# A change to a kernel

A Trainium2 kernel in raw Bass. Each change is traced through the code before it is run; then its result is given, and at the end why.

## The inputs

From the reference program:

~~~python
D_MODEL = 1024
BATCH = 1
SEQ = 128
DEPTH = 4
DEC_BATCH = 1
DEC_SEQ = 128
PAST_LEN = 128
GRID_W = 64
N_MIXERS = 3
N_A = (DEPTH + 2) // 3
N_B = (DEPTH + 1) // 3
N_C = DEPTH // 3
NORM_EPS = 1e-6
D_FF = 256 * ((8 * D_MODEL // 3 + 255) // 256)
FFN_CONV = 3
ML_D_IN = 2 * D_MODEL
ML_HEADS = 4
ML_DK = ML_D_IN // (2 * ML_HEADS)
ML_DV = ML_D_IN // ML_HEADS
ML_CONV = 3
ML_CHUNK = 128
HEAD_DIM = 64
SWA_HEADS = D_MODEL // HEAD_DIM
SWA_KV = SWA_HEADS // 4
SWA_WINDOW = 128
Q_BLOCK = 128
ROPE_BASE = 10000.0
NA_HEADS = D_MODEL // HEAD_DIM
NA_KH = 8
NA_KW = 16
NEG_INF = -1e30
kernel_name = 'hybrid_mlstm_swa_natten_diffusion_step'
~~~

The reference program's inputs, by name, type and shape:

~~~text
x_prompt: float32 [1, 128, 1024]
x_sample: float32 [1, 128, 1024]
state_mlstm_C: float32 [1, 2, 2, 4, 256, 512]
state_mlstm_n: float32 [1, 2, 2, 4, 256]
state_mlstm_m: float32 [1, 2, 2, 4]
cache_swa_k: float32 [1, 1, 4, 128, 64]
cache_swa_v: float32 [1, 1, 4, 128, 64]
cache_na_k: float32 [1, 1, 16, 128, 64]
cache_na_v: float32 [1, 1, 16, 128, 64]
c: float32 [1, 1024]
c_ctx: float32 [1024]
ada_w: float32 [4, 1024, 6144]
ada_b: float32 [4, 6144]
norm_w: float32 [4, 2, 1024]
final_norm_w: float32 [1024]
ffn_w_up: float32 [4, 1024, 5632]
ffn_conv_w: float32 [4, 3, 5632]
ffn_conv_b: float32 [4, 5632]
ffn_w_down: float32 [4, 2816, 1024]
ml_w_up: float32 [2, 1024, 4096]
ml_conv_w: float32 [2, 3, 2048]
ml_conv_b: float32 [2, 2048]
ml_w_qk: float32 [2, 2048, 2048]
ml_w_v: float32 [2, 2048, 2048]
ml_w_gate: float32 [2, 2048, 16]
ml_b_gate: float32 [2, 16]
ml_norm_w: float32 [2, 2048]
ml_skip: float32 [2, 2048]
ml_w_down: float32 [2, 2048, 1024]
swa_w_qkv: float32 [1, 1024, 1536]
swa_sink: float32 [1, 16]
swa_w_o: float32 [1, 1024, 1024]
na_w_qkv: float32 [1, 1024, 3072]
na_rpb: float32 [1, 16, 15, 31]
na_w_o: float32 [1, 1024, 1024]
~~~

## The kernel

This version passes the check below. Parts that the changes do not touch are left out, as marked.

~~~python
import numpy as np
import concourse.bass as bass
import concourse.mybir as mybir
F32 = mybir.dt.float32
F32R = mybir.dt.float32r
ALU = mybir.AluOpType
ACT = mybir.ActivationFunctionType
AX_X = mybir.AxisListType.X
P = 128
D = 1024
DEPTH = 4
T = 128
NS = 2
TOK = NS * T
KD = D // P
# ... lines 16 to 20 left out
MH = 4
DK = DIN // (2 * MH)
DV = DIN // MH
HD = 64
NH = D // HD
# ... lines 26 to 44 left out
COL = {}
# ... lines 46 to 120 left out
def unit(u, nk):
    if nk == KD and u < 4 * nk:
        half, rest = divmod(u, 2 * nk)
        pair, rest = divmod(rest, nk)
        return pair, half * nk // 2 + rest // 2, rest % 2
    pair, rest = divmod(u, 2 * nk)
# ... lines 127 to 129 left out
def units(w, t):
    out = []
    for u in range(16 * t, 16 * t + 16):
        pair, k, rest = unit(u, w.shape[0] // P)
# ... lines 134 to 136 left out
def host_tile(tile, w):
    kind, i = tile[0], tile[1]
    j = ML_INDEX.get(i, 0)
    if kind == "ada":
        p, k = divmod(tile[2], ADA_PHASE)
        rows = w["ada_w"][i][k * P:(k + 1) * P]
# ... lines 143 to 167 left out
HEAD_ORDER = [4 * g + p // 2 + 2 * (p % 2) for g in range(NH // 4) for p in range(4)]
# ... lines 169 to 176 left out
    def put(name, a, rows=P):
# ... lines 178 to 230 left out
def build(nc, io):
    base = (nc.sbuf_base + 63) // 64 * 64
    KB = 1024
    def sb(name, cols, dt, at, rows=P):
# ... lines 235 to 269 left out
    RB = sb("RB", 2 * TOK, F32, rW)
    RBW = sb("RBW", T, F32, rW + 2 * KB)
# ... lines 272 to 277 left out
    vrow = sb("vrow", NS * D, F32, rA + 16 * KB)
# ... lines 279 to 282 left out
    cache = sb("cache", 2 * D, F32, rB + 20 * KB)
    Ea = [sb("Ea0", 4 * T, F32, rA + 24 * KB), sb("Ea1", 4 * TOK, F32, rB + 28 * KB)]
    Sa = sb("Sa", 4 * TOK, F32, rX)
    PTa = [sb("PTa0", 4 * T, F32, rT + 8 * KB), sb("PTa1", 4 * TOK, F32, rX + 4 * KB)]
    O_hi = sb("O_hi", KD * TOK, F32R, rW)
    O_lo = sb("O_lo", KD * TOK, F32R, rA)
# ... lines 289 to 291 left out
    at = 192 * KB
    def small_sb(name, cols, dt=F32, rows=P):
        nonlocal at
        t = sb(name, cols, dt, at, rows)
# ... lines 296 to 317 left out
    last_e = small_sb("last_e", 2 * MH)
# ... lines 319 to 321 left out
    sums = small_sb("sums", 4)
# ... lines 323 to 326 left out
    ps = [nc.alloc_psum_tensor(f"ps{b}", [P, 512], F32) for b in range(8)]
    ACC, UP, ADA_PS, MISC = ps[0:4], ps[4:6], ps[6], ps[7]
    SCORES = (UP[1], MISC)
    def sc(name, k=0, n=1, rows=P, r0=0):
        return small[r0:r0 + rows, COL[name] + k:COL[name] + k + n]
    ident = small[:, COL["ident"]:COL["ident"] + P]
    def v3(ap, b):
        return ap.rearrange("p (a b) -> p a b", b=b)
    names = """raw0 raw1 raw2 raw3 hi_done lo_done half_used
# ... lines 336 to 346 left out
        s_mm nm_done exp_done esink_in esink_done rsum_done pn_done pt_mm pt_a pt_d o_mm o_hi o_lo
        yt_mm yrow_a yrow_d y_landed""".split()
    S = {n: nc.alloc_semaphore(n) for n in names}
# ... lines 350 to 363 left out
    def split_lo(dve, n):
# ... lines 365 to 367 left out
        for h in range(2):
            m = 2 * n + h
            dve.wait_ge(S["hi_done"], m + 1)
            dve.tensor_tensor(spl_lo[m % SPL][:, :], raw[r % RAW][:, h * HALF:(h + 1) * HALF],
                              spl_hi[m % SPL][:, :].bitcast(F32), ALU.subtract).then_inc(S["lo_done"], 1)
    def tile_used(eng, n):
        eng.wait_ge(S["half_used"], 2 * n + 2)
    def pair_used(eng, n0, nk, pair):
        eng.wait_ge(S["half_used"], 2 * n0 + -(-pair_end(pair, nk) // 8))
    def ends_pair(nk, t):
        return [p for p in range(4) if -(-pair_end(p, nk) // 16) == t + 1]
# ... lines 379 to 394 stand in the diff
        def __call__(self, ins):
            ins.then_inc(self.sem, 1)
            self.n += 1
        def wait(self):
            self.eng.wait_ge(self.sem, self.n)
    with nc.Block() as block:
        @block.sync
# ... lines 402 to 412 left out
        def _(pe):
            def weights_stationary(n, chunk, k0, bank, first, last, norm=None):
                for h in range(2):
                    m = 2 * n + h
                    pe.wait_ge(S["lo_done"], m + 1)
                    if norm is not None:
                        pe.wait_ge(S["h_done"], 4 * norm + 2 * h + 2)
                    for b in range(2):
                        for k in range(4):
                            c = slice(k * 256 + b * P, k * 256 + b * P + P)
# ... lines 423 to 427 left out
                            pe.matmul(out, w_hi, x_hi, start=st, stop=False, skip_group_check=True)
                            pe.matmul(out, w_hi, x_lo, start=False, stop=False, skip_group_check=True)
                            mm = pe.matmul(out, w_lo, x_hi, start=False, stop=en, skip_group_check=True)
                    mm.then_inc(S["half_used"], 1)
            def rows_stationary(n, chunk, first, last):
                for h in range(2):
                    m = 2 * n + h
                    pe.wait_ge(S["lo_done"], m + 1)
                    for s in range(NS):
                        a_hi, a_lo = chunk(h, s)
                        for a, parts in ((a_hi, (spl_hi, spl_lo)), (a_lo, (spl_hi,))):
                            for w in parts:
                                for c in range(2):
                                    st = first and h == 0 and a is a_hi and w is spl_hi
                                    en = last and h == 1 and a is a_lo
                                    mm = pe.matmul(ACC[2 * s + c][:, :], a, w[m % SPL][:, c * 512:(c + 1) * 512], start=st,
                                                   stop=en, skip_group_check=True)
                    mm.then_inc(S["half_used"], 1)
            def half_rows(tile, banks, h_base=None):
                t = tile[-1]
                for h in range(2):
                    m = 2 * INDEX[tile] + h
                    pe.wait_ge(S["lo_done"], m + 1)
                    if h_base is not None:
                        pe.wait_ge(S["h_done"], h_base + 2 * t + h + 1)
                    for k in range(2):
                        for s in range(NS):
                            a_hi, a_lo = both(H_hi, H_lo)(4 * t + 2 * h + k, s)
                            for a, w in ((a_hi, spl_hi), (a_hi, spl_lo), (a_lo, spl_hi)):
                                mm = pe.matmul(banks[s][:, :], a, w[m % SPL][:, k * 512:(k + 1) * 512],
                                               start=t == h == k == 0 and a is a_hi and w is spl_hi,
                                               stop=t == h == k == 1 and a is a_lo, skip_group_check=True)
                    mm.then_inc(S["half_used"], 1)
            def project(n0, t, nk, chunk, ready=None, halves=(0, 1)):
                for h in halves:
                    m = 2 * (n0 + t) + h
                    pe.wait_ge(S["lo_done"], m + 1)
                    if ready is not None:
                        ready(2 * t + h)
                    for c in range(8):
                        pair, k, o = unit(16 * t + 8 * h + c, nk)
                        w_hi, w_lo = (w[m % SPL][:, c * P:(c + 1) * P] for w in (spl_hi, spl_lo))
                        x_hi, x_lo = chunk(k)
                        out = ACC[pair][:, o * TOK:(o + 1) * TOK]
                        st, en = k == 0 and o == 0, k == nk - 1 and o == 1
                        pe.matmul(out, w_hi, x_hi, start=st, stop=False, skip_group_check=True)
                        pe.matmul(out, w_hi, x_lo, start=False, stop=False, skip_group_check=True)
                        mm = pe.matmul(out, w_lo, x_hi, start=False, stop=en, skip_group_check=True)
                    mm.then_inc(S["half_used"], 1)
            def ada(i, g):
# ... lines 478 to 482 left out
                for j in range(4):
                    mm = pe.matmul(ADA_PS[32 * j:32 * j + ADA_M, 0:ADA_N], cond_wide[:, k * ADA_M:(k + 1) * ADA_M],
                                   raw[r % RAW][:, j * ADA_N:(j + 1) * ADA_N], start=k == 0, stop=k == ADA_PHASE - 1,
                                   skip_group_check=True)
# ... lines 487 to 492 left out
            def mod_rows(i, phase):
                pe.wait_ge(S["modb_done"], 3 * i + phase + 1)
                for b in range(4):
                    mm = pe.transpose(ADA_PS[:, b * P:(b + 1) * P], mod_b[:, b * P:(b + 1) * P], ident)
                mm.then_inc(S["modT_mm"], 1)
            def col(t, k, s=None):
                o = k * TOK + (0 if s is None else s * T)
                return t[:, o:o + (TOK if s is None else T)]
            def both(hi, lo):
                return lambda k, s=None: (col(hi, k, s), col(lo, k, s))
            def squares(q, pair):
                pe.wait_ge(S["sq_done"], 4 * q + pair + 1)
                for c in range(2):
                    for s in range(NS):
                        mm = pe.matmul(MISC[:, s:s + 1], sq[pair % 2][:, c * TOK + s * T:c * TOK + (s + 1) * T], sc("ones"),
                                       start=pair == 0 and c == 0 and s == 0, stop=pair == 3 and c == 1,
                                       skip_group_check=True)
                mm.then_inc(S["ssq_mm"], 1)
            def norm(q):
# ... lines 512 to 517 left out
                pe.matmul(MISC[:, TOK:2 * TOK], sc("ones").to_broadcast([P, P]), diag[:, :], start=True, stop=True,
                          skip_group_check=True).then_inc(S["rbc_mm"], 1)
                fill(after)
            def mlstm(i):
                j = ML_INDEX[i]
                n0 = INDEX["ml_x", i, 0]
                for t in range(8):
                    pe.wait_ge(S["conv_done"], 8 * j + t + 1)
                    weights_stationary(n0 + t, both(H_hi, H_lo), 0, UP[t % 2], True, True,
# ... lines 527 to 530 left out
                for k in range(KI):
                    w_hi, w_lo = wg_hi[:, 16 * k:16 * k + 16], wg_lo[:, 16 * k:16 * k + 16]
                    a_hi, a_lo = both(A_hi, A_lo)(k)
                    pe.matmul(MISC[0:16, 0:TOK], w_hi, a_hi, start=k == 0, stop=False)
                    pe.matmul(MISC[0:16, 0:TOK], w_hi, a_lo, start=False, stop=False)
                    mm = pe.matmul(MISC[0:16, 0:TOK], w_lo, a_hi, start=False, stop=k == KI - 1)
                mm.then_inc(S["gates_mm"], 1)
                n0 = INDEX["ml_qk", i, 0, 0]
                for t in range(16):
                    if t % 2 == 0:
                        pe.wait_ge(S["qk_evac"], 8 * j + t // 2 + 1)
                    weights_stationary(n0 + t, both(B_hi, B_lo), 8 * (t % 2), UP[(t // 2) % 2], t % 2 == 0, t % 2 == 1)
# ... lines 543 to 545 left out
                for b in range(2):
                    for hs in range(4 * b, 4 * b + 4):
                        h, s = hs // 2, hs % 2
                        for c in range(2):
                            mm = pe.matmul(ACC[b][:, (hs % 4) * T:(hs % 4 + 1) * T], col(K, 2 * h + c, s),
                                           col(Q, 2 * h + c, s), start=hs % 4 == 0 and c == 0, stop=c == 1,
                                           skip_group_check=True)
                    mm.then_inc(S["st_mm"], 1)
                for b in range(2):
                    for c in range(4):
                        mm = pe.transpose(ACC[2 + b][:, c * P:(c + 1) * P], col(K, 4 * b + c, 0), ident)
                    mm.then_inc(S["st_mm"], 1)
                pe.wait_ge(S["row_dve"], ROW_DVE * j + ROW_C)
                for s in range(NS):
                    mm = pe.transpose(MISC[:, 36 * s:36 * s + 36], gc[0:36, s * T:(s + 1) * T], ident[0:36, 0:36])
# ... lines 561 to 581 left out
                def gate_z(t):
                    pe.wait_ge(S["z_silu"], 8 * j + t + 1)
                    weights_stationary(INDEX["ml_z", i, t], both(H_hi, H_lo), 0, UP[t % 2], True, True)
                for h in range(MH):
# ... lines 586 to 605 left out
                for t in range(8):
                    project(n0, t, KI, both(A_hi, A_lo), ready)
                    if t == 2:
                        pe.wait_ge(S["n_evac"], MH * (j + 1))
                    if t in (3, 5):
                        squares(2 * i + 1, (t - 3) // 2)
            def state_rows(j, h):
                q = 4 * j + h
                if h == 0:
                    pe.wait_ge(S["row_dve"], ROW_DVE * (j + 1))
                    pe.wait_ge(S["row_act"], ROW_ACT * (j + 1))
                else:
# ... lines 618 to 630 stand in the diff
                pe.wait_ge(S["em_done"], 2 * q + 2)
                pe.wait_ge(S["p_done"], q + 1)
                pe.wait_ge(S["qs_done"], q + 1)
                pe.matmul(UP[0][:, :], sc("ones").to_broadcast([P, P]), Pw[h % 2][:, :], start=True, stop=False,
                          skip_group_check=True)
                for d in range(2):
                    for c in range(2):
                        o = 16 * j + (4 * d + h) * 2 + c
                        mm = pe.matmul(UP[0][:, (2 * d + 1) * T:(2 * d + 2) * T],
                                       sc("n0", o).to_broadcast([P, P]), state_queries(h, d)[:, c, :],
                                       start=False, stop=d == 1 and c == 1, skip_group_check=True)
                mm.then_inc(S["den_mm"], 1)
            def values(i, j, h):
# ... lines 644 to 647 left out
                pe.matmul(ACC[1][:, :], PT[:, h * TOK + T:(h + 1) * TOK], v[:, DIN + h * DV:DIN + (h + 1) * DV],
                          start=True, stop=False, skip_group_check=True)
                pe.wait_ge(S["qs_lo_done"], q + 1)
                for d in range(2):
                    m = 2 * n + d
                    pe.wait_ge(S["lo_done"], m + 1)
                    for c in range(2):
                        o = slice((2 * c + d) * T, (2 * c + d + 1) * T)
                        for a, w in ((qs_hi, spl_hi), (qs_hi, spl_lo), (qs_lo, spl_hi)):
                            mm = pe.matmul(ACC[1][:, :], a[:, o], w[m % SPL][:, c * DV:(c + 1) * DV], start=False,
                                           stop=d == 1 and c == 1 and a is qs_lo, skip_group_check=True)
                    mm.then_inc(S["half_used"], 1)
            def state(j, h):
# ... lines 661 to 672 left out
                for d in range(2):
                    mm = pe.matmul(MISC[0:1, d * DK:(d + 1) * DK], last_e[:, 2 * h + d:2 * h + d + 1],
                                   knat[:, h * DK:(h + 1) * DK], start=d == 0, stop=d == 1, skip_group_check=True)
                mm.then_inc(S["n_mm"], 1)
            def head_rows(j, h):
# ... lines 678 to 680 left out
                for f in range(4):
                    for s in range(NS):
                        o = ((f % 2) * 2 + s) * T
                        mm = pe.transpose(ACC[2 + f // 2][:, o:o + T], hn[:, s * DV + f * P:s * DV + (f + 1) * P], ident)
                mm.then_inc(S["ht_mm"], 1)
            def attention(i):
                a = i - 1
                nb = 4 if a == 0 else 8
                A, B = (ACC[0], ACC[1]), (UP[1], MISC)
                o0 = INDEX["o", i, 0]
                def attended(k):
                    o = o_column(k)
                    return O_hi[:, o:o + TOK], O_lo[:, o:o + TOK]
                def queries(hh, banks, rows, roped=None):
                    pe.wait_ge(S["row_a"], rows)
                    pe.wait_ge(S["row_d"], rows)
                    if roped:
                        pe.wait_ge(S["roped"], roped)
                    for b in range(2):
                        for p in range(4):
                            pr, s = 4 * hh + 2 * b + p // 2, p % 2
                            mm = pe.transpose(banks[b][:, p * T:(p + 1) * T],
                                              qrow[:, s * D + pr * P:s * D + (pr + 1) * P], ident)
                        mm.then_inc(S["tq_mm"], 1)
                def keys(hh):
                    for b, bank in enumerate((ACC[2], ACC[3], UP[0])):
                        for p in range(4):
                            blk, src = divmod(12 * hh + 4 * b + p, 3)
                            rows = cache[:, blk * P:(blk + 1) * P] if src == 2 else \
                                krow[:, src * nb * P + blk * P:src * nb * P + (blk + 1) * P]
                            mm = pe.transpose(bank[:, p * T:(p + 1) * T], rows, ident)
                        mm.then_inc(S["tk_mm"], 1)
                def scores(u):
# ... lines 714 to 718 left out
                    for p in range(4):
                        hd = HEAD_ORDER[4 * g + p]
                        r0 = HD * (hd % 2)
                        blk = hd // 4 if a == 0 else hd // 2
                        q_ = qT[r0:r0 + HD, (hd // 2) * TOK + s * T:(hd // 2) * TOK + (s + 1) * T]
                        mm = pe.matmul(SCORES[p // 2][:, (p % 2) * width:(p % 2 + 1) * width], q_,
                                       kT[r0:r0 + HD, blk * 3 * T + s * T:blk * 3 * T + s * T + width],
                                       start=p % 2 == 0, stop=p % 2 == 1, skip_group_check=True)
                    mm.then_inc(S["s_mm"], 1)
                def weights(u):
# ... lines 729 to 735 left out
                    for b in range(1 + s):
                        for p in range(4):
                            o = (4 * b + p) * T
                            mm = pe.transpose(ACC[2 + b][:, p * T:(p + 1) * T], Ea[s][:, o:o + T], ident)
                    mm.then_inc(S["pt_mm"], 1)
                def values(u):
                    g, s = u // 2, u % 2
                    w = 8 * a + u
                    pe.wait_ge(S["pt_a"], w + 1)
# ... lines 745 to 764 stand in the diff
                        half_rows(("kv", i, t), A, 8 * i)
                    for t in range(2):
                        half_rows(("q", i, 0, t), B)
                    pe.wait_ge(S["roped"], 1)
                    pe.wait_ge(S["cache_landed"], 16)
                    keys(0)
# ... lines 771 to 817 left out
                else:
# ... lines 819 to 854 left out
                    pe.wait_ge(S["row_a"], 7)
                    pe.wait_ge(S["row_d"], 7)
                    half_rows(("qkv", i, 2, 1, 0), A)
                    pe.wait_ge(S["pt_a"], 8 * a + 4)
                    pe.wait_ge(S["pt_d"], 4 * a + 2)
                    queries(1, (ACC[2], ACC[3]), 7)
                    values(3)
# ... lines 862 to 868 stand in the diff
                    pe.wait_ge(S["tk_d"], 3)
                    scores(4)
                    pe.wait_ge(S["row_a"], 8)
                    pe.wait_ge(S["row_d"], 8)
                    output_half(0)
                    mod_rows(i, 1)
                    scores(5)
# ... lines 876 to 882 left out
                    scores(7)
                    fill(2)
                    weights(6)
                    values(5)
                    fill(2)
                    weights(7)
                    values(6)
# ... lines 890 to 896 stand in the diff
                        mod_rows(i, 2)
                    elif t == 2:
                        squares(2 * i + 1, 0)
                        squares(2 * i + 1, 1)
            def ffn(i):
                n0 = INDEX["ffn_up", i, 0]
                for j in range(NJ):
                    k = NJ * i + j
                    g_bank, v_bank = (ACC[2], ACC[3]) if j % 2 else (UP[0], UP[1])
# ... lines 906 to 937 left out
            for g in range(4):
                pe.wait_ge(S["hm_done"], 4 * 2 * DEPTH + g + 1)
                for s in range(NS):
                    for c in range(2):
                        k = 2 * g + c
                        mm = pe.transpose(ACC[g][:, s * TOK + c * P:s * TOK + (c + 1) * P],
                                          yT[:, k * TOK + s * T:k * TOK + (s + 1) * T], ident)
                mm.then_inc(S["yt_mm"], 1)
        @block.scalar
        def _(act):
            def copy(out, in_, sem, scale=1.0):
                act.activation(out, in_, ACT.Copy, scale=scale).then_inc(S[sem], 1)
            def square(q, pair):
                if q == 0:
                    act.wait_ge(S["x_loaded"], 16)
                else:
                    act.wait_ge(S["x_done"], 4 * q - 4 + pair + 1)
                if 4 * q + pair >= 2:
                    act.wait_ge(S["ssq_mm"], 4 * q + pair - 1)
                act.activation(sq[pair % 2][:, :], x[:, pair * 512:(pair + 1) * 512], ACT.Square
                               ).then_inc(S["sq_done"], 1)
            def norm(q):
                for g in range(4):
                    act.wait_ge(S["hf_done"], 4 * q + g + 1)
                    copy(H_hi[:, g * 512:(g + 1) * 512], hf[g % 2][:, :], "hhi_done")
            def project(n0, count, nk, q, begin=0):
                for t in range(begin, count):
                    split_hi(act, n0 + t + 1)
                    for pair in ends_pair(nk, t - 1):
                        square(q, pair)
# ... lines 968 to 973 left out
            def mlstm(i):
# ... lines 975 to 977 left out
                def silu_hi(t):
# ... lines 979 to 983 left out
                    copy(part(B_hi, t), ow[t % 2][:, :], "xc_hi")
                for t in range(8):
                    split_hi(act, n0 + t + 1)
                    tile_used(act, n0 + t)
                    copy(part(A_hi, t), UP[t % 2][:, :], "xm_hi")
                    for b in range(2):
                        w = COL["ml_conv_w"] + (3 * j + 1) * KI + 2 * t + b
                        c = COL["ml_conv_b"] + j * KI + 2 * t + b
                        act.activation(t1[t % 2][:, b * TOK:(b + 1) * TOK], UP[t % 2][:, b * TOK:(b + 1) * TOK],
# ... lines 993 to 998 left out
                copy(wg_hi[:, :], wg_raw[:, :], "wg_hi_done")
                n0 = INDEX["ml_qk", i, 0, 0]
                for g in range(4):
                    split_hi(act, n0 + 2 * g + 1)
                    if g == 0:
                        act.wait_ge(S["gates_mm"], j + 1)
                        act.activation(g16[0:16, :], MISC[0:16, 0:TOK], ACT.Identity,
                                       bias=sc("b_gate", j, rows=16)).then_inc(S["g16_done"], 1)
# ... lines 1007 to 1016 left out
                    if g == 3:
                        act.wait_ge(S["row_dve"], ROW_DVE * j + ROW_G)
                        act.activation(RBW[0:36, :], RB[0:36, T:TOK], ACT.Exp,
                                       bias=sc("m0", j, rows=36)).then_inc(S["row_act"], 1)
# ... lines 1021 to 1030 left out
                for d in range(2):
                    act.dma_start(io["new_m"][0, j, d:d + 1, :].rearrange("a h -> h a"),
                                  m_out[32 * d:32 * d + MH, :]).then_inc(S["m_landed"], 16)
                for half in range(2):
# ... lines 1035 to 1040 left out
                    for c in range(2):
                        copy(v[:, half * 1024 + c * 512:half * 1024 + (c + 1) * 512], ACC[c][:, :], "v_evac_a")
                def z_silu(t):
                    tile_used(act, INDEX["ml_z", i, t])
                    act.wait_ge(S["z_mul"], 8 * j + t + 1)
                    act.activation(t1[t % 2][:, :], UP[t % 2][:, :], ACT.Silu).then_inc(S["z_silu"], 1)
                def z_hi(t):
                    act.wait_ge(S["z_mul"], 2 + 8 * j + t + 1)
                    copy(part(A_hi, t), part(XCS, t), "z_hi")
                act.wait_ge(S["pt_done"], 4 * (j + 1))
                act.wait_ge(S["qs2_done"], 4 * (j + 1))
                for h in range(MH):
# ... lines 1053 to 1066 left out
            def exps(j, h):
# ... lines 1068 to 1075 left out
                for d in range(2):
                    act.activation(Em[h % 2][:, d * TOK:(d + 1) * TOK], UP[d][:, TOK:2 * TOK],
                                   ACT.Exp).then_inc(S["em_done"], 1)
                act.wait_ge(S["e_done"], 5 * q + 4)
                copy(last_e[:, 2 * h:2 * h + 2], E[h % 2][:, T - 1:TOK + 1:TOK - T + 1], "e_done")
            def head(i, j, h):
# ... lines 1082 to 1085 left out
                copy(qs_hi[:, :], Q[:, 2 * h * TOK:(2 * h + 2) * TOK], "qs_hi_done")
# ... lines 1087 to 1095 left out
                for e in range(4):
                    act.wait_ge(S["cn_mm"], 4 * q + e + 1)
                    copy(c_stage[:, e * DV:(e + 1) * DV], ACC[2 + e % 2][:, :], "cn_evac")
                act.wait_ge(S["cn_evac"], 4 * q + 4)
                for d in range(2):
                    act.dma_start(io["new_C"][0, j, d, h].rearrange("(c p) v -> p c v", p=P),
                                  v3(c_stage[:, d * HALF:(d + 1) * HALF], DV)).then_inc(S["c_landed"], 16)
# ... lines 1103 to 1105 left out
                copy(n_out[0:1, :], MISC[0:1, :], "n_evac")
# ... lines 1107 to 1109 left out
            def attention(i):
                a = i - 1
                nb = 4 if a == 0 else 8
                name = "swa" if a == 0 else "na"
                act.dma_start(cache[:, 0:2 * nb * P], io[name + "_cache"]).then_inc(S["cache_landed"], 16)
# ... lines 1115 to 1118 left out
                def rows(t, hh, bank):
                    copy(t[:, hh * 512:(hh + 1) * 512], bank[:, :], "row_a")
                def queries(hh, bank):
                    act.wait_ge(S["tq_mm"], 4 * a + 2 * hh + 1)
                    copy(qT[:, 2 * hh * 512:(2 * hh + 1) * 512], bank[:, :], "tq_a")
                def keys(hh):
                    for b, bank in ((0, ACC[2]), (2, UP[0])):
                        act.wait_ge(S["tk_mm"], 3 * (a + hh) + b + 1)
                        copy(kT[:, (3 * hh + b) * 512:(3 * hh + b + 1) * 512], bank[:, :], "tk_a")
# ... lines 1128 to 1130 left out
                def exps(u):
# ... lines 1132 to 1135 left out
                    for k in range(4):
                        if a == 1 and s == 1:
                            src, scale = Sa[:, k * width:(k + 1) * width], 1.0
                        else:
                            src, scale = SCORES[k // 2][:, (k % 2) * width:(k % 2 + 1) * width], HD ** -0.5
                        act.activation(Ea[s][:, k * width:(k + 1) * width], src, ACT.Exp, bias=nm[:, k:k + 1],
                                       scale=scale, accum_out=sums[:, k:k + 1]).then_inc(S["exp_done"], 1)
                    if a == 0:
                        act.wait_ge(S["esink_in"], w + 1)
                        act.activation(esink[:, :], esink[:, :], ACT.Exp).then_inc(S["esink_done"], 1)
                def weights(u):
                    w = 8 * a + u
                    act.wait_ge(S["pt_mm"], w + 1)
# ... lines 1149 to 1156 stand in the diff
                    used("kv", i, 1)
                    for s in range(NS):
                        act.wait_ge(S["row_k"], s + 1)
                        copy(vrow[:, s * 512:(s + 1) * 512].rearrange("p (h e d) -> p h e d", e=2, d=HD),
                             ACC[s][:, 256:512].rearrange("p (h e d) -> p h e d", e=1, d=HD)
                             .to_broadcast([P, KV, 2, HD]), "row_v")
                    split("q", i, 0, 1)
                    act.wait_ge(S["row_v"], 1)
                    for which, t in zip("kv", (krow, vrow)):
                        export(which, t[:, 0:512].rearrange("p (h e d) -> p h e d", e=2, d=HD)[:, :, 0, :])
                    split("q", i, 1, 0)
                    used("q", i, 0, 1)
                    rows(qrow, 0, UP[1])
# ... lines 1170 to 1175 left out
                    rows(qrow, 1, ACC[0])
# ... lines 1177 to 1189 left out
                else:
# ... lines 1191 to 1194 left out
                    rows(qrow, 0, ACC[0])
# ... lines 1196 to 1198 left out
                    rows(krow, 0, UP[1])
# ... lines 1200 to 1204 left out
                    rows(vrow, 0, ACC[0])
# ... lines 1206 to 1211 left out
                    rows(qrow, 1, ACC[0])
# ... lines 1213 to 1221 left out
                    rows(krow, 1, ACC[0])
# ... lines 1223 to 1229 left out
                    rows(vrow, 1, ACC[0])
# ... lines 1231 to 1233 left out
                    for which, t in zip("kv", (krow, vrow)):
                        export(which, t[:, 0:D].rearrange("p (h d) -> p h d", d=HD))
# ... lines 1236 to 1246 left out
            def ffn(i):
# ... lines 1248 to 1250 left out
                def taps(dst, bank, j, blk, sem):
                    for b in range(2):
                        k = blk + 2 * j + b
# ... lines 1254 to 1258 left out
                def gated_hi(j):
                    act.wait_ge(S["gt_done"], NJ * i + j + 1)
                    copy(G_hi[:, j * 512:(j + 1) * 512], gt[j % 2][:, :], "ghi_done")
                for j in range(NJ):
                    k = NJ * i + j
                    g_bank, v_bank = (ACC[2], ACC[3]) if j % 2 else (UP[0], UP[1])
# ... lines 1265 to 1288 left out
            for k, name in enumerate(("z_silu", "qk_evac")):
                act.activation(credit[0:1, 4 + k:5 + k], sc("ones", rows=1), ACT.Copy).then_inc(S[name], 2)
# ... lines 1291 to 1315 left out
        def _(dve):
# ... lines 1317 to 1342 left out
            def residual(r, pair):
# ... lines 1344 to 1349 left out
                dve.wait_ge(S["x_done"], 4 * r + pair + 1)
            def inverse_rms(q):
                dve.wait_ge(S["ssq_mm"], 4 * q + 4)
                dve.tensor_scalar(var[:, :], MISC[:, 0:NS], 1.0 / D, EPS, ALU.mult, ALU.add).then_inc(S["xvar_done"], 1)
                dve.wait_ge(S["rstd_done"], q + 1)
                dve.tensor_tensor(v3(diag[:, :], T), ident.unsqueeze(1).to_broadcast([P, NS, T]),
                                  rstd[:, :].unsqueeze(2).to_broadcast([P, NS, T]), ALU.mult).then_inc(S["diag_done"], 1)
# ... lines 1357 to 1362 left out
            def norm(q):
                inverse_rms(q)
                def h_lo(g):
                    dve.wait_ge(S["hhi_done"], 4 * q + g + 1)
                    dve.tensor_tensor(H_lo[:, g * 512:(g + 1) * 512], hf[g % 2][:, :],
                                      H_hi[:, g * 512:(g + 1) * 512].bitcast(F32), ALU.subtract).then_inc(S["h_done"], 1)
# ... lines 1369 to 1387 left out
            def side_taps(dst, bank, blk, before, after, half_sem, half_base, done_sem):
# ... lines 1389 to 1403 left out
            def mlstm(i):
# ... lines 1405 to 1407 left out
                def xc_lo(t):
                    dve.wait_ge(S["xc_hi"], 8 * j + t + 1)
                    dve.tensor_tensor(part(B_lo, t), ow[t % 2][:, :], part(B_hi, t).bitcast(F32),
                                      ALU.subtract).then_inc(S["xc_lo"], 1)
# ... lines 1412 to 1424 left out
                dve.tensor_tensor(wg_lo[:, :], wg_raw[:, :], wg_hi[:, :].bitcast(F32),
                                  ALU.subtract).then_inc(S["wg_done"], 1)
# ... lines 1427 to 1429 left out
                for g in range(4):
# ... lines 1431 to 1437 left out
                    if g == 2:
# ... lines 1439 to 1442 left out
                        def scan(dst, src, add, op, initial):
                            for r0, step in ((0, 1), (32, -1)):
                                for s in range(NS):
                                    o = slice(s * T, (s + 1) * T)
                                    rows = slice(r0, r0 + MH)
# ... lines 1448 to 1496 left out
                def z_lo(t):
                    dve.wait_ge(S["z_hi"], 8 * j + t + 1)
                    dve.tensor_tensor(part(A_lo, t), part(XCS, t), part(A_hi, t).bitcast(F32),
                                      ALU.subtract).then_inc(S["z_lo"], 1)
# ... lines 1501 to 1538 left out
            def reciprocals(j, h):
# ... lines 1540 to 1546 left out
                link(dve.tensor_tensor(own[:, :], UP[0][:, :], own[:, :], ALU.max))
                link.wait()
                dve.reciprocal(own[:, :], own[:, :]).then_inc(S["den_done"], 1)
            def scaled_queries(j, h):
                q = 4 * j + h
                dve.wait_ge(S["den_done"], q + 1)
                for d in range(2):
                    ins = dve.tensor_tensor(state_queries(h, d), state_queries(h, d),
                                            den[h % 2][:, d * TOK + T:(d + 1) * TOK].unsqueeze(1).to_broadcast([P, 2, T]),
                                            ALU.mult)
                ins.then_inc(S["qs2_done"], 1)
            def head(i, j, h):
# ... lines 1559 to 1561 left out
                dve.tensor_tensor(qs_lo[:, :], Q[:, 2 * h * TOK:(2 * h + 2) * TOK], qs_hi[:, :].bitcast(F32),
                                  ALU.subtract).then_inc(S["qs_lo_done"], 1)
# ... lines 1564 to 1573 left out
                for s in range(NS):
                    dve.tensor_scalar(hn[:, s * DV:(s + 1) * DV], ACC[s][:, :], mv[:, 2 * s:2 * s + 1],
                                      rstd[:, s:s + 1], ALU.subtract, ALU.mult).then_inc(S["hn_done"], 1)
            def head_columns(j, h):
                q = 4 * j + h
                dve.wait_ge(S["ht_mm"], q + 1)
                for f in range(4):
                    k = 4 * h + f
                    o = slice(k * TOK, (k + 1) * TOK)
# ... lines 1583 to 1585 left out
            def rope(t, c0, count):
# ... lines 1587 to 1592 left out
                for f in range(2):
                    for e in range(2):
                        link(dve.tensor_tensor(uv[:, :, f, e, :], xv[:, :, f, 1 - e, :],
                                               tab[:, f, e, :].unsqueeze(1).to_broadcast([P, heads, 16]), ALU.mult))
                link(dve.tensor_tensor(v3(rope_t[:, 0:w], HD), v3(t[:, c0:c0 + w], HD),
                                       sc("cos", 0, 64).unsqueeze(1).to_broadcast([P, heads, HD]), ALU.mult))
                link.wait()
                dve.tensor_tensor(t[:, c0:c0 + w], rope_t[:, 0:w], rope_u[:, 0:w], ALU.add).then_inc(S["roped"], 1)
            def attention(i):
# ... lines 1602 to 1606 left out
                def rows(t, hh, bank):
# ... lines 1608 to 1614 left out
                def maxima(u):
# ... lines 1616 to 1619 left out
                    if s == 0 or a == 0:
                        for b in range(2):
                            link(dve.tensor_reduce(mx[:, 2 * b:2 * b + 2], v3(SCORES[b][:, 0:2 * width], width),
                                                   AX_X, ALU.max))
                    else:
                        for b in range(2):
                            sa, sp_ = v3(Sa[:, b * 512:(b + 1) * 512], TOK), v3(SCORES[b][:, :], TOK)
                            hd = 4 * g + 2 * b
                            link(dve.scalar_tensor_tensor(sa[:, :, 0:T], sp_[:, :, 0:T], HD ** -0.5,
                                                          v3(bias[:, hd * T:(hd + 2) * T], T), ALU.mult, ALU.add))
                            link(dve.tensor_scalar(sa[:, :, T:TOK], sp_[:, :, T:TOK], HD ** -0.5, None, ALU.mult))
                        link.wait()
                        link(dve.tensor_reduce(mx[:, :], v3(Sa[:, :], TOK), AX_X, ALU.max))
                    link.wait()
                    if a == 0:
                        dve.scalar_tensor_tensor(nm[:, :], mx[:, :], -HD ** -0.5, nsink[:, 4 * g:4 * g + 4], ALU.mult,
                                                 ALU.min).then_inc(S["nm_done"], 1)
                        dve.wait_ge(S["nm_done"], w + 1)
                        dve.tensor_tensor(esink[:, :], nm[:, :], nsink[:, 4 * g:4 * g + 4],
                                          ALU.subtract).then_inc(S["esink_in"], 1)
                    else:
                        dve.tensor_scalar(nm[:, :], mx[:, :], -1.0 if s else -HD ** -0.5, None,
# ... lines 1642 to 1647 left out
                        link(dve.tensor_tensor(sums[:, :], sums[:, :], esink[:, :], ALU.add))
                        link.wait()
                    if w:
                        dve.wait_ge(S["pn_done"], w)
                    dve.reciprocal(rsum[:, :], sums[:, :]).then_inc(S["rsum_done"], 1)
                def weights(u):
                    dve.wait_ge(S["pt_mm"], 8 * a + u + 1)
# ... lines 1655 to 1664 stand in the diff
                    used("kv", i, 1)
                    for s in range(NS):
                        dve.tensor_copy(
                            krow[:, s * 512:(s + 1) * 512].rearrange("p (h e d) -> p h e d", e=2, d=HD),
                            ACC[s][:, 0:256].rearrange("p (h e d) -> p h e d", e=1, d=HD)
                            .to_broadcast([P, KV, 2, HD])).then_inc(S["row_k"], 1)
# ... lines 1671 to 1676 left out
                    rows(qrow, 0, MISC)
# ... lines 1678 to 1686 left out
                    rows(qrow, 1, ACC[1])
# ... lines 1688 to 1715 left out
                else:
# ... lines 1717 to 1719 left out
                    rows(qrow, 0, ACC[1])
                    split("qkv", i, 1, 0, 1)
                    dve.wait_ge(S["bias_landed"], 16)
                    link(dve.tensor_tensor(v3(bias[:, :], T), v3(bias[:, :], T),
                                           sc("na_mask", 0, T).unsqueeze(1).to_broadcast([P, NH, T]), ALU.add))
                    split("qkv", i, 2, 0, 0)
                    used("qkv", i, 1, 0, 1)
                    rows(krow, 0, MISC)
# ... lines 1728 to 1732 left out
                    rows(vrow, 0, ACC[1])
# ... lines 1734 to 1740 left out
                    rows(qrow, 1, ACC[1])
# ... lines 1742 to 1751 left out
                    rows(krow, 1, ACC[1])
# ... lines 1753 to 1759 left out
                    rows(vrow, 1, ACC[1])
# ... lines 1761 to 1780 left out
            def ffn(i):
                n0 = INDEX["ffn_up", i, 0]
                w0 = COL["ffn_conv_w"] + 3 * i * FB
                def gated_lo(j):
                    dve.wait_ge(S["ghi_done"], NJ * i + j + 1)
                    o = slice(j * 512, (j + 1) * 512)
                    dve.tensor_tensor(G_lo[:, o], gt[j % 2][:, :], G_hi[:, o].bitcast(F32),
                                      ALU.subtract).then_inc(S["glo_done"], 1)
# ... lines 1789 to 1830 left out
            for g in (1, 3):
                dve.wait_ge(S["yt_mm"], g + 1)
                dve.tensor_copy(y_columns(g), v3(ACC[g][:, :], TOK)).then_inc(S["yrow_d"], 1)
        @block.gpsimd
        def _(pool):
# ... lines 1836 to 1860 left out
            for i in range(DEPTH):
                norm(2 * i)
                if MIXER[i] == "mlstm":
# ... lines 1864 to 1871 left out
                    for h in range(MH):
# ... lines 1873 to 1877 left out
                        pool.tensor_tensor(v3(Pw[h % 2][:, :], TOK), v3(E[h % 2][:, :], TOK),
                                           weights.to_broadcast([P, 2, TOK]), ALU.mult).then_inc(S["p_done"], 1)
# ... lines 1880 to 1924 left out
~~~

## The check

Each version is built for the chip and then run in the instruction-level simulator with its race detector on. The run must end, and the outputs must be finite and agree with the reference within bounds. A version can fail by a data race, a semaphore race, a deadlock, NaN or inf, wrong values, a read of memory that it has not written, or a refusal by the build. The simulator fills memory that was never written with NaN and refuses most reads of bytes that still belong to an earlier tile.

## Change 1, to the kernel above

~~~diff
--- before.py
+++ after.py
@@ -379,16 +379,14 @@
     def o_column(k):
         g = k // 2
         return 512 * (2 * (g % 2) + g // 2) + TOK * (k % 2)
-    def out_half(t, g, s, e):
+    def out_pairs(t, g, s):
         o = o_column(2 * g)
-        return t[HD * e:HD * e + HD, o:o + 2 * TOK].rearrange("p (a s t) -> p a s t", s=2, t=T)[:, :, s, :]
+        return t[:, o:o + 2 * TOK].rearrange("p (a s t) -> p a s t", s=2, t=T)[:, :, s, :]
     def state_queries(h, d=None):
         t = Q[:, 2 * h * TOK:(2 * h + 2) * TOK].rearrange("p (c d t) -> p c d t", c=2, d=2)
         return t if d is None else t[:, :, d, :]
     def y_columns(g):
         return v3(yrow[:, :], D)[:, :, g * TOK:(g + 1) * TOK]
-    def psum_half(e):
-        return UP[0][HD * e:HD * e + HD, :].rearrange("p (a e t) -> p a e t", e=2, t=T)[:, :, e, :]
     class Link:
         def __init__(self, eng, name):
             self.eng, self.sem, self.n = eng, S[name], 0
@@ -618,13 +616,12 @@
                     pe.wait_ge(S["den_done"], q)
                     pe.wait_ge(S["em_done"], 2 * q)
                     pe.wait_ge(S["qs_done"], q)
-                for d in range(2):
-                    pe.matmul(UP[d][:, :], ident[0:36, 32 * d + h:32 * d + h + 1].to_broadcast([36, P]), RB[0:36, :],
-                              start=True, stop=True)
-                for d in range(2):
-                    mm = pe.matmul(MISC[:, d * T:(d + 1) * T],
-                                   ident[0:36, 32 * d + h:32 * d + h + 1].to_broadcast([36, P]), RBW[0:36, :],
-                                   start=d == 0, stop=d == 1, skip_group_check=True)
+                for rows in (RB, RBW):
+                    for d in range(2):
+                        r = slice(32 * d, 32 * d + MH)
+                        out = UP[d][:, :] if rows is RB else MISC[:, d * T:(d + 1) * T]
+                        mm = pe.matmul(out, ident[r, 32 * d + h:32 * d + h + 1].to_broadcast([MH, P]), rows[r, :],
+                                       start=rows is RB or d == 0, stop=rows is RB or d == 1, skip_group_check=True)
                 mm.then_inc(S["bc_mm"], 1)
             def denominators(j, h):
                 q = 4 * j + h
@@ -745,20 +742,21 @@
                     if s:
                         pe.wait_ge(S["pt_d"], w // 2 + 1)
                     if w:
-                        pe.wait_ge(S["o_lo"], 2 * w)
-                    for p in range(4):
-                        hd = HEAD_ORDER[4 * g + p]
-                        k = hd % 4
-                        blk = hd // 4 if a == 0 else hd // 2
-                        for e in range(1 + s):
-                            o = (p * (1 + s) + e) * T
-                            vals = cache[:, (nb + blk) * P:(nb + blk + 1) * P] if e else \
-                                vrow[:, s * nb * P + blk * P:s * nb * P + (blk + 1) * P]
-                            mm = pe.matmul(UP[0][:, k * T:(k + 1) * T], vals, PTa[s][:, o:o + T],
-                                           start=p == 0 and e == 0, stop=e == s, skip_group_check=True)
+                        pe.wait_ge(S["o_lo"], w)
+                    for pair in range(2):
+                        for src in range(1 + s):
+                            for e in range(2):
+                                hd = 4 * g + 2 * pair + e
+                                blk = hd // 4 if a == 0 else hd // 2
+                                o = ((2 * e + pair) * (1 + s) + src) * T
+                                c = blk * P + HD * e
+                                vals = cache[:, nb * P + c:nb * P + c + HD] if src else \
+                                    vrow[:, s * nb * P + c:s * nb * P + c + HD]
+                                mm = pe.matmul(UP[0][HD * e:HD * e + HD, pair * T:(pair + 1) * T], vals, PTa[s][:, o:o + T],
+                                               start=pair == 0 and src == 0, stop=src == s, skip_group_check=True)
                     mm.then_inc(S["o_mm"], 1)
                 def output_half(h):
-                    pe.wait_ge(S["o_lo"], 16 * a + 8)
+                    pe.wait_ge(S["o_lo"], 8 * a + 4)
                     project(o0, 0, KD, attended, halves=(h,))
                 if a == 0:
                     for t in range(2):
@@ -862,7 +860,7 @@
                     half_rows(("qkv", i, 2, 1, 1), A)
                     pe.wait_ge(S["tq_a"], 4)
                     pe.wait_ge(S["tq_d"], 4)
-                    pe.wait_ge(S["o_lo"], 16 * a + 8)
+                    pe.wait_ge(S["o_lo"], 8 * a + 4)
                     keys(1)
                     fill(1)
                     pe.wait_ge(S["tk_a"], 6)
@@ -890,7 +888,7 @@
                     fill(1)
                     values(7)
                     fill(1)
-                pe.wait_ge(S["o_lo"], 16 * (a + 1))
+                pe.wait_ge(S["o_lo"], 8 * (a + 1))
                 for t in range(1, 4):
                     project(o0, t, KD, attended)
                     if t == 1:
@@ -1149,8 +1147,7 @@
                     copy(PTa[u % 2][:, 0:512], ACC[2][:, :], "pt_a")
                 def attended(u):
                     act.wait_ge(S["o_mm"], 8 * a + u + 1)
-                    for e in range(2):
-                        copy(out_half(O_hi, u // 2, u % 2, e), psum_half(e), "o_hi")
+                    copy(out_pairs(O_hi, u // 2, u % 2), v3(UP[0][:, 0:TOK], T), "o_hi")
                 if a == 0:
                     split("kv", i, 1)
                     split("q", i, 0, 0)
@@ -1655,10 +1652,9 @@
                     dve.tensor_copy(PTa[1][:, 512:1024], ACC[3][:, :]).then_inc(S["pt_d"], 1)
                 def attended(u):
                     g, s = u // 2, u % 2
-                    dve.wait_ge(S["o_hi"], 2 * (8 * a + u) + 2)
-                    for e in range(2):
-                        dve.tensor_tensor(out_half(O_lo, g, s, e), psum_half(e), out_half(O_hi, g, s, e).bitcast(F32),
-                                          ALU.subtract).then_inc(S["o_lo"], 1)
+                    dve.wait_ge(S["o_hi"], 8 * a + u + 1)
+                    dve.tensor_tensor(out_pairs(O_lo, g, s), v3(UP[0][:, 0:TOK], T), out_pairs(O_hi, g, s).bitcast(F32),
+                                      ALU.subtract).then_inc(S["o_lo"], 1)
                 if a == 0:
                     split("kv", i, 1)
                     split("q", i, 0, 0)
~~~

### Trace

1. The diff, in order.
- Helpers: `out_half` and `psum_half` go; `out_pairs(t, g, s)` gives all 128 partitions.
- `state_rows`: the contraction drops from `[0:36]` to rows `32*d:32*d+MH` of `ident`, `RB` and `RBW`. Outputs stay `UP[0]`, `UP[1]` and `MISC[:, d*T:(d+1)*T]`; `bc_mm` is unchanged.
- PE `values`: the `o_lo` wait goes from `2*w` to `w`. Four or eight matmuls of M=128 become as many of M=64 into `UP[0]` halves, columns 0:256.
- `output_half`, the wait before `keys(1)` and the wait before the last `project` loop: `o_lo` thresholds halve.
- ACT `attended`: one copy instead of two, so `o_hi` gets +1 per u.
- DVE `attended`: one subtract, waits `8*a+u+1`, so `o_lo` gets +1 per u.

2. Semaphore counts. ACT gives `o_hi` one per u; DVE waits `8*a+u+1`. With a=0, u=0 that is 1; u=7 is 8; a=1, u=0 is 9. `o_lo` likewise. `values` waits w=8a+u before writing `UP[0]`: for w=1 one subtract is done; for w=15 fifteen are. `output_half` needs groups 0 and 1, units 0 to 3: 4 for a=0, 12 for a=1, and `8*a+4` gives these. The wait before `keys(1)`, in the a=1 branch, is 12, and the final one is 8 or 16. Every old threshold was exactly twice the new one. The counts agree.

3. Is the head mapping kept? `HEAD_ORDER` with p gives local head `p//2 + 2*(p%2)`. For local head 2*pair+e that means p=2e+pair: p=0 is head 0, p=1 head 2, p=2 head 1, p=3 head 3. The new offset `((2*e+pair)*(1+s)+src)*T` is therefore the old `(p*(1+s)+e)*T`. For s=1, pair=1, e=1, src=1: (3*2+1)*128=896, the last block of the 1024 columns of `PTa[1]`. For s=0 the highest is 384, inside 512.

4. Are the value columns the same? Formerly the whole 128-column block went to 128 partitions, and `psum_half(e)` kept partitions 64e to 64e+63. Now `c = blk*P + HD*e` selects just those columns, so output partition 64e+r comes from value column 64e+r. `nb*P + c` equals `(nb+blk)*P + HD*e`, and the `vrow` offset matches too. For a=0, `blk = hd//4` points at a block in which `to_broadcast` duplicates the head; for a=1, hd=2*blk+e. Both match.

5. Accumulation in `UP[0]`. The first e=0 matmul has start and clears quadrants 0 and 1 of the bank; the first e=1 matmul has start and clears quadrants 2 and 3. The Trainium skill's PSUM page states that `first_mm` clears a bank only on the quadrants the output touches, so neither undoes the other. With s=1 the src=1 matmuls add on columns 0:128. Pair 1, src 0 has no start, finds clear bits on columns 128:256 and overwrites; its src=1 adds. Both halves contract over all 128 partitions, so they are different column tiles of full row height, which may write one bank on disjoint partitions. That is legal: M=64 starts at partition 0 or 64.

6. Evacuation. `v3(UP[0][:, 0:TOK], T)` is [128, 2, 128]. `out_pairs` takes 512 columns as (a s t) and fixes s, also [128, 2, 128]; a is the pair, as in the old `out_half`. All 128 partitions by 256 columns were written by the four (pair, e) outputs. ACT reads first, DVE waits for `o_hi`, PE waits for `o_lo`: no two engines touch the bank together. The DVE op has one PSUM input and one SBUF input. This closes.

7. `state_rows`, values. For d=0, `ident[0:4, h]` is one at row h; for d=1, `ident[32:36, 32+h]` is one at row 32+h. The broadcast stationary is [4, 128] and the moving operand `RB[32d:32d+4, :]` starts on the same partition. The selected row is as before, and the dropped rows had zero weight. Partition starts 0 and 32 are legal row-tile positions. Arithmetically the result is unchanged.

8. `state_rows`, placement in the array. Question: what does the smaller K change besides the sum? With 36 rows from partition 0 both d matmuls spanned row groups 0 and 1, overlapping in the array. With K=4, d=0 sits in row group 0 and d=1 in row group 1. The order issued is now:
   - RB, d=0: row tile 0, bank `UP[0]`.
   - RB, d=1: row tile 32, bank `UP[1]`.
   - RBW, d=0: row tile 0, bank `MISC`, columns 0:128, all four quadrants.
   - RBW, d=1: row tile 32, bank `MISC`, columns 128:256, all four quadrants.
   
   The first two write separate banks. The last two are neighbours on the queue with no wait between them, in different row tiles, on the same bank and quadrants.

9. Does queue order protect them? The Trainium skill's TensorE page says matmuls of different row tiles run concurrently, starting about 4 ns apart; their ordered starts and ends do not keep their streams apart. Its PSUM page says different row tiles cannot access one bank at the same time, that software must synchronize them, and that such a pair into one bank × quadrant raises `PSUM_COLLISION`. Disjoint columns do not help, because the conflict goes by bank × quadrant. These are 128 columns per matmul, well above the 4 at which the error is seen. No `wait_ge` lies between the two; the only increment is `bc_mm` after the last.

10. Does other code share this pattern? In `scores`, `r0 = HD * (hd % 2)` gives row tiles 0 and 64, but through `HEAD_ORDER` p=0,1 are even heads in `SCORES[0]` and p=2,3 odd heads in `SCORES[1]`: one row tile per bank. The `ADA_PS` matmuls differ by output partition, hence column tile. The new `MISC` pair is the only printed one that puts two row tiles in one bank.

11. Other neighbours. `state` writes `MISC[0:1, ...]` with K=128, which overlaps every row group, so it does not run beside the small tiles. `denominators` writes `UP[0]` after waiting for `em_done`. Several lines of the head loop are left out, but they cannot come between two matmuls of this loop.

12. Weighing. The attention rewrite holds in counts, layout, flags and shapes; its riskiest access, the two-half start into `UP[0]`, is closed by the quadrant rule. The remaining fault is the `MISC` pair in `state_rows`, met at the first mLSTM head and on every later one: two unordered row-tile writes into one PSUM bank. The forecast is a bank conflict reported as a race. The doubt is whether the detector tells row tiles apart; if it does not, the values are right and the version passes.

Verdict before the run: it fails with a data race (chance of passing: 36 in 100).

### Result

The version failed with a data race.

~~~text
PsumBankConflict: PSUM bank conflict (core 0): PE WRITE(ps7) and the earlier PE WRITE(ps7) both use PSUM bank 7, partitions 0-31, and nothing orders them: the earlier instruction is PE instruction #1298 and engine PE is only synchronized with PE instructions through #1295. PSUM collision: two Tensor Engine matmuls from different row tiles (stationary operands at SBUF partitions 0 and 32, tiling mode 32x128) write the same PSUM bank quadrant (partitions 0-127 and 0-127) without ordering. The PE array runs different row tiles of one tiling mode concurrently; on trn2 this is NRT error 1004 (PSUM_COLLISION) at 4 or more fp32 columns per matmul and silently wrong sums at 1-2 columns.
Prior Instruction I-2304 :  PE Matmult out=[dt.float32@ps7_set:[[512, 128], [1, 128]]] in=[dt.float32@RBW_101_set:[[128, 4], [1, 128]], dt.float32@small_130_set:[[1677, 4], [0, 128]]] start_tensor_calc=True stop_tensor_calc=False tile_size=(32, 128) tile_position=(0, 0) 
Current Instruction I-2305 :  PE Matmult out=[dt.float32@ps7_set+128:[[512, 128], [1, 128]]] in=[dt.float32@RBW_101_set+4096:[[128, 4], [1, 128]], dt.float32@small_130_set+53696:[[1677, 4], [0, 128]]] start_tensor_calc=False stop_tensor_calc=True tile_size=(32, 128) tile_position=(32, 0)  update:S[bc_mm]++1
~~~

## Trying a fix

Steps 8 and 9 found this. I-2304 and I-2305 are the `RBW` matmuls of `state_rows`: positions (0, 0) and (32, 0), into `ps7`, which is `MISC`. Slicing `RBW` by `r` set it off. Both must again share one row tile; the `RB` pair has two banks.

~~~diff
--- before.py
+++ after.py
@@ -619,7 +619,7 @@
                 for rows in (RB, RBW):
                     for d in range(2):
-                        r = slice(32 * d, 32 * d + MH)
+                        r = slice(32 * d, 32 * d + MH) if rows is RB else slice(0, 36)
                         out = UP[d][:, :] if rows is RB else MISC[:, d * T:(d + 1) * T]
-                        mm = pe.matmul(out, ident[r, 32 * d + h:32 * d + h + 1].to_broadcast([MH, P]), rows[r, :],
+                        mm = pe.matmul(out, ident[r, 32 * d + h:32 * d + h + 1].to_broadcast([r.stop - r.start, P]), rows[r, :],
                                        start=rows is RB or d == 0, stop=rows is RB or d == 1, skip_group_check=True)
                 mm.then_inc(S["bc_mm"], 1)
~~~

Both `MISC` matmuls now contract rows 0 to 35 from one start partition, as in the passing kernel, so queue order suffices. `RB` keeps its four-row contractions into `UP[0]` and `UP[1]`. No count or allocation changes. The remaining risk is the rewritten attention, which the first run never reached: its 64-partition outputs and halved thresholds closed in the trace, but left-out lines could hold another user of `o_hi` or `o_lo`. A pass is likely. Chance of passing: 86 in 100.

The patched version passed the check.

The run confirms the cure within the simulator; the patched version was not run on a chip. The rewritten attention passed along with it. The patch gives up the four-row contraction for `RBW`, while `RB` keeps it. "Both must again share one row tile" is too strong: separate banks, or a real wait between the two matmuls, would also have closed the fault. The printed code shows no second place to mend.

## Why change 1 failed

The deciding rule is that two matmuls from different row tiles of one tiling mode may not write one PSUM bank and quadrant unordered; it comes from the Trainium skill's PSUM page. Before the change, both matmuls contracted 36 rows from partition 0 and so shared one row tile, where queue order was enough.

A chip would be harmed too (this kernel was not run on one): by that page each such pair, at 128 columns per matmul, raises the collision error.

The trace in hindsight. The forecast of a data race was right. Steps 8 and 9 decided it, and the result settles the doubt in step 12: the detector does tell row tiles apart. Recounted, the `o_lo` thresholds are 4 and 12 at mid-mixer and 8 and 16 at the end, and the last `PTa[1]` offset is 7*128 = 896, as written. Step 11 rested partly on left-out lines in the head loop. The attention rewrite cleared in steps 2 to 6 also stands in the patched version, including the two-half writes into `UP[0]`, and passes the check.

To carry over. When contractions are cut so that matmuls fall into different row tiles, here rows starting at 0 and 32, list the row tile and PSUM bank of each neighbouring matmul. Two different row tiles of one tiling mode need separate banks or quadrants, or a real ordering, even if their columns are disjoint.
